# A change to a kernel

A Trainium2 kernel in Tile. Each change is traced through the code before it is run; then its result is given, and at the end why.

## The inputs

From the reference program:

~~~python
D_MODEL = 1024
BATCH = 1
SEQ = 1024
DEPTH = 1
CHUNK = 64
Q_BLOCK = 128
D_MIX = D_MODEL
DIFF_HEADS = 4
DIFF_QK_DIM = 64
DIFF_V_DIM = 2 * DIFF_QK_DIM
DIFF_WIDTH = DIFF_HEADS * DIFF_V_DIM
MLA_HEADS = 4
MLA_Q_RANK = 256
MLA_KV_RANK = 128
MLA_NOPE_DIM = 128
MLA_ROPE_DIM = 64
MLA_QK_DIM = MLA_NOPE_DIM + MLA_ROPE_DIM
MLA_V_DIM = 128
MLA_WIDTH = MLA_HEADS * MLA_V_DIM
ROPE_THETA = 10000.0
REL_BUCKETS = 32
REL_MAX_DIST = 128
RMS_EPS = 1e-6
NEG_INF = -1e30
COL_DIFF_Q = DIFF_HEADS * 2 * DIFF_QK_DIM
COL_DIFF_K = DIFF_HEADS * 2 * DIFF_QK_DIM
COL_DIFF_V = DIFF_WIDTH
COL_MLA_CQ = MLA_Q_RANK
COL_MLA_CKV = MLA_KV_RANK
COL_MLA_KR = MLA_ROPE_DIM
COL_GATE = D_MIX
IN_COLS = COL_DIFF_Q + COL_DIFF_K + COL_DIFF_V + COL_MLA_CQ + COL_MLA_CKV + COL_MLA_KR + COL_GATE
kernel_name = "hybrid_diffattn_mla_parallel_heads"
_drawn_inputs = setup_inputs
def setup_inputs(seed: int = 0) -> dict:
    key = jax.random.key(seed)
    ks = jax.random.split(key, 24)
    f32 = jnp.float32
    nrm = lambda k, shape, s: jax.random.normal(k, shape, f32) * s
    gain = lambda k, shape: 1.0 + 0.1 * jax.random.normal(k, shape, f32)
    x = jax.random.normal(ks[0], (BATCH, SEQ, D_MODEL), f32)
    c = jax.random.normal(ks[1], (BATCH, D_MODEL), f32)
    offset = jax.random.randint(ks[2], (BATCH, 1), 0, 1024, dtype=jnp.int32) * CHUNK
    positions = (offset + jnp.arange(SEQ, dtype=jnp.int32)[None, :]).astype(jnp.int32)
    return {
        "x": x,
        "c": c,
        "positions": positions,
        "rel_bias": nrm(ks[3], (REL_BUCKETS, DIFF_HEADS), 0.5),
        "ada_w": nrm(ks[4], (DEPTH, D_MODEL, 3 * D_MODEL), 0.5 * D_MODEL ** -0.5),
        "ada_b": nrm(ks[5], (DEPTH, 3 * D_MODEL), 0.02),
        "norm_g": gain(ks[6], (DEPTH, D_MODEL)),
        "w_in": nrm(ks[7], (DEPTH, D_MODEL, IN_COLS), D_MODEL ** -0.5),
        "diff_q_norm": gain(ks[8], (DEPTH, DIFF_QK_DIM)),
        "diff_k_norm": gain(ks[9], (DEPTH, DIFF_QK_DIM)),
        "diff_lambda": nrm(ks[10], (DEPTH, 4, DIFF_QK_DIM), 0.1),
        "diff_sub_norm": gain(ks[11], (DEPTH, DIFF_V_DIM)),
        "mla_q_a_norm": gain(ks[12], (DEPTH, MLA_Q_RANK)),
        "mla_kv_a_norm": gain(ks[13], (DEPTH, MLA_KV_RANK)),
        "w_uq": nrm(ks[14], (DEPTH, MLA_Q_RANK, MLA_HEADS * MLA_QK_DIM), MLA_Q_RANK ** -0.5),
        "w_uk": nrm(ks[15], (DEPTH, MLA_KV_RANK, MLA_HEADS * MLA_NOPE_DIM), MLA_KV_RANK ** -0.5),
        "w_uv": nrm(ks[16], (DEPTH, MLA_KV_RANK, MLA_HEADS * MLA_V_DIM), MLA_KV_RANK ** -0.5),
        "mla_q_norm": gain(ks[17], (DEPTH, MLA_QK_DIM)),
        "mla_k_norm": gain(ks[18], (DEPTH, MLA_QK_DIM)),
        "w_out": nrm(ks[19], (DEPTH, D_MIX, D_MODEL), D_MIX ** -0.5),
    }
def setup_inputs(seed=0):
    import zlib
    import numpy as np
    out = dict(_drawn_inputs(seed))
    spreads = {}
    factors = {'rel_bias': 3.541,
     'ada_b': 5.018,
     'norm_g': 4.028,
     'diff_q_norm': 8.0,
     'diff_k_norm': 8.0,
     'diff_lambda': 8.0,
     'diff_sub_norm': 4.566,
     'mla_q_a_norm': 8.0,
     'mla_kv_a_norm': 8.0,
     'w_uq': 4.119,
     'w_uk': 4.461,
     'mla_q_norm': 8.0,
     'mla_k_norm': 8.0}
    for name, (base, spread) in spreads.items():
        noise = np.random.default_rng([zlib.crc32(name.encode()), seed]).standard_normal(out[name].shape)
        drawn = base * np.exp(spread * noise) if base else spread * noise
        out[name] = __import__('jax').numpy.asarray(drawn.astype(out[name].dtype))
    for name, factor in factors.items():
        out[name] = (out[name] * factor).astype(out[name].dtype)
    return out
~~~

## The kernel

This version passes the check below. Parts that the changes do not touch are left out, as marked.

~~~python
import math
from contextlib import ExitStack
import concourse.bass as bass
import concourse.tile as tile
from concourse import mybir
from concourse.masks import make_identity
F32 = mybir.dt.float32
F32R = mybir.dt.float32r
I32 = mybir.dt.int32
AF = mybir.ActivationFunctionType
ALU = mybir.AluOpType
AX = mybir.AxisListType
PSUM = bass.MemoryType.PSUM
DRAM = bass.MemoryType.DRAM
P = 128
S = 1024
D = 1024
NT = S // P
KT = D // P
# ... lines 20 to 29 left out
BANKS = {"a": 2, "b": 3, "c": 2, "t": 1}
GMIN = -88.0
FIRST = "acactc"
FILL = (1, 1, 1, 1, 1, 1, 1, 1, 1, 1, 0, 0)
STAGES = {"st": 2, "mst": 3}
EVAC = 300
WRAW = 5
W_LONG, W_ALL = 3, 8
PARTIAL = 2
# ... lines 39 to 43 left out
class Fused:
    def __init__(self, ctx, tc, ins, out, general, tagname, flag=None):
        self.flag = flag
        self.ctx, self.tc, self.nc = ctx, tc, tc.nc
        self.i, self.out = ins, out
        self.general = general
        self.pre = tagname
    def pool(self, ctx, name, bufs=1, **kw):
        return ctx.enter_context(self.tc.tile_pool(name=self.pre + name, bufs=bufs, **kw))
    def mm3(self, out, wh, wl, xh, xl, start, stop):
        t = self.nc.tensor
        t.matmul(out, wh, xh, start=start, stop=False)
        t.matmul(out, wh, xl, start=False, stop=False)
        t.matmul(out, wl, xh, start=False, stop=stop)
# ... lines 58 to 62 left out
        a(t, ss, AF.Ln, bias=self.eps_t, scale=scale)
# ... lines 64 to 79 left out
        self.ident, self.ones = (t.bitcast(F32) for t in (self.ident_r, self.ones_r))
# ... lines 81 to 102 left out
    def gain_products(self):
# ... lines 104 to 119 left out
        pr = t[:, 512:640].rearrange("p (a n) -> p a n", a=2)
        ls = t[:, 640:642]
        v.tensor_tensor(pr, dl[:, :, 0, :], dl[:, :, 1, :], op=ALU.mult)
        v.tensor_reduce(ls, pr, axis=AX.X, op=ALU.add)
# ... lines 124 to 126 left out
    def rope_tables(self):
# ... lines 128 to 131 left out
        parts = [t[:, h * 256 : h * 256 + 256] for t in [self.scratch(tag) for tag in ("mst", "mst", "mst", "st")] for h in range(2)]
        raw = parts.pop()
# ... lines 134 to 149 left out
        if not self.general:
            v.tensor_scalar(n, ang, 1.0 / (2.0 * math.pi), MAGIC, op0=ALU.mult, op1=ALU.add)
            v.tensor_scalar(n, n, -MAGIC, None, op0=ALU.add)
            p1 = 6.28125
# ... lines 154 to 158 left out
        else:
# ... lines 160 to 162 left out
            hi, lo, tot, f = buf(), buf(), buf(), buf()
# ... lines 164 to 197 left out
        for h in range(2):
            sl = slice(h * 32, h * 32 + 32)
            v.tensor_scalar(self.cc[:, :, sl], sh, 1.0, None, op0=ALU.add)
            v.tensor_scalar(self.sc[:, :, sl], ch, -1.0 if h == 0 else 1.0, None, op0=ALU.mult)
    def prologue(self):
# ... lines 203 to 206 left out
        self.rctx = ExitStack()
# ... lines 208 to 212 left out
        self.md_d = spill.tile([2, 4, P, S], F32, name="md_d")
# ... lines 214 to 216 left out
        self.dv_d, self.mv_d = (spill.tile([4, P, NT, P], F32, name=f"{n}v_d") for n in "dm")
# ... lines 218 to 310 left out
        def modulated(b, k, src=None):
            h32 = xp.tile([P, 512], F32, name="h32", tag="h32", bufs=3)
            sl = slice(512 * b, 512 * b + 512)
# ... lines 314 to 316 left out
            self.hTl[b].append(hp.tile([P, 512], F32R, name="hTl", tag="hl", bufs=2 * KT))
            v.scalar_tensor_tensor(self.hTl[b][k], h32, shift, self.hTh[:, k, sl].bitcast(F32), op0=ALU.add, op1=ALU.subtract)
        acc = {}
        def step(k, tiles, between={}):
            n = unit[2]
            hi, lo = unit[0][k], unit[1][k]
            for m, s in enumerate(tiles):
                if m in between:
                    between[m]()
                if k == 0:
                    tag = "aaccbbb"[s]
                    acc[s] = pt.tile([P, 512], F32, name="u1", tag=tag, bufs=BANKS[tag])
# ... lines 329 to 352 left out
        with self.tc.manual_schedule(engines={E.PE, E.DVE, E.Activation, E.Pool}):
# ... lines 354 to 415 left out
            for k in range(1, KT):
                more = k + 1 < KT
# ... lines 418 to 444 left out
    def bank(self, tag, name):
        return self.pt.tile([P, 512], F32, name=name, tag=tag, bufs=BANKS[tag])
    def fetch_rows(self, col, k, n):
        w = self.i["w_in"][0].rearrange("(k p) n -> p k n", p=P)
        raw = self.wp.tile([P, 512], F32, name="wraw", tag="wraw", bufs=WRAW)[:, :n]
# ... lines 450 to 452 left out
        pool, bufs = (self.wp, W_LONG) if self.wn % W_ALL < W_LONG else (self.w2, W_ALL - W_LONG)
        self.wn += 1
        return [pool.tile([P, 512], F32R, name=f"w{x}", tag=f"w{x}", bufs=bufs) for x in "hl"]
    def split_rows(self, unit, raw, pool):
        nc = self.nc
        hi, lo, n = unit
        h, l = (t[:, :n] for t in self.weight_pair())
        nc.scalar.copy(h, raw)
        (nc.gpsimd if pool else nc.vector).tensor_tensor(l, raw, h.bitcast(F32), op=ALU.subtract)
# ... lines 462 to 468 left out
    def unit_mm(self, acc, s, k, unit):
        hi, lo, n = unit
        sl = slice(s * P, s * P + P)
# ... lines 472 to 494 left out
    def spill(self, dst, h0, s, t, a=True, scale=None, tag="st"):
        nc = self.nc
        st = self.tmp.tile([P, 4, P], F32, name="st", tag=tag, bufs=STAGES[tag])
# ... lines 498 to 505 left out
    def evac_v(self, t, s, dst, a):
        st = self.tmp.tile([P, 512], F32, name="vst", tag="vst", bufs=2)
        if a:
            self.nc.scalar.copy(st, t)
        else:
            self.nc.vector.tensor_copy(st, t)
        self.nc.sync.dma_start(dst.rearrange("h p s n -> p h s n")[:, :, s, :], st.rearrange("p (h n) -> p h n", h=4))
    def mla_evac(self, t, s):
        lat = self.lat[s] = self.tmp.tile([P, 448], F32, name="lat", tag="lat", bufs=NT)
# ... lines 515 to 529 left out
    def mla_weights(self):
        nc, v, a, i, tmp = self.nc, self.nc.vector, self.nc.scalar, self.i, self.tmp
        def load(src, n, g, nm):
            hi = tmp.tile([P, n], F32R, name=f"{nm}h")
            lo = tmp.tile([P, n], F32R, name=f"{nm}l")
            w = n if n <= 512 else n // 2
            for c0 in range(0, n, w):
                sl = slice(c0, c0 + w)
                raw = self.wp.tile([P, 512], F32, name="wraw", tag="wraw", bufs=WRAW)[:, :w]
                nc.sync.dma_start(raw, src[:, sl])
                a.activation(hi[:, sl], raw, AF.Identity, scale=g)
                v.scalar_tensor_tensor(lo[:, sl], raw, g, hi[:, sl].bitcast(F32), op0=ALU.mult, op1=ALU.subtract)
            return hi, lo
# ... lines 543 to 554 left out
    def split(self, hi, lo, src):
        g = self.nc.gpsimd
        g.tensor_scalar(hi, src, 1.0, 0.0, op0=ALU.mult, op1=ALU.add)
        g.tensor_tensor(lo, src, hi.bitcast(F32), op=ALU.subtract)
    def mla_tile(self, s):
        nc, v, a, tmp, pt = self.nc, self.nc.vector, self.nc.scalar, self.tmp, self.pt
        lat = self.lat.pop(s)
# ... lines 562 to 574 left out
        yield
        kn = pt.tile([P, 4, P], F32, name="kn", tag="b", bufs=3)
        self.mm3(kn.rearrange("p h n -> p (h n)"), ch[:, 2], cl[:, 2], *self.wk, True, True)
# ... lines 578 to 592 left out
        vv = pt.tile([P, 512], F32, name="vv", tag="b", bufs=3)
        self.mm3(vv, ch[:, 2], cl[:, 2], *self.wv, True, True)
        self.evac_v(vv, s, self.mv_d, True)
        qn = tmp.tile([P, 4, P], F32, name="qn", tag="qn", bufs=1)
        qp = tmp.tile([P, 4, 64], F32, name="qp", tag="qp", bufs=1)
        for b in range(2):
            qq = pt.tile([P, 2, 192], F32, name="qu", tag="b", bufs=3)
            sl = slice(b * 384, b * 384 + 384)
            for k in range(2):
                wh, wl = self.wq[k]
                self.mm3(qq.rearrange("p h n -> p (h n)"), ch[:, k], cl[:, k], wh[:, sl], wl[:, sl], k == 0, k == 1)
# ... lines 604 to 609 left out
            hs = slice(2 * b, 2 * b + 2)
# ... lines 611 to 615 left out
        yield
# ... lines 617 to 621 left out
        yield
# ... lines 623 to 627 left out
    def projections(self):
# ... lines 629 to 631 left out
        tiles = [self.mla_tile(s) for s in range(NT)]
        mla = [[] for _ in range(26)]
        mla[0].append(tiles[0])
        n = 1
        for s in range(NT):
            mla[n] += [tiles[s]] + ([tiles[s - 1]] if s else [])
            mla[n + 1].append(tiles[s])
            n += 3 if s < 6 else 2
            mla[n - 1 if s < NT - 1 else n].append(tiles[min(s + 1, NT - 1)])
        late, count = [], [0]
        bias = self.bias_steps()
        next(bias, None)
        def token_unit(unit, evac, gate=None):
            for s in range(NT):
                t = self.bank("ac"[s % 2], "u")
                for k in range(KT):
                    self.unit_mm(t, s, k, unit)
                with self.tc.high_priority(offset=EVAC):
                    late.append(evac(t, s))
                if len(late) > 1:
                    fn = late.pop(0)
                    if fn is not None:
                        fn()
                for step in mla.pop(0):
                    next(step, None)
                if gate is not None:
                    next(gate, None)
                count[0] += 1
                if count[0] >= BIAS_AT:
                    next(bias, None)
        token_unit(self.dk_unit, lambda t, s: self.evac_qk(t, s, self.dk_d, True))
        gate = self.output_gate()
        token_unit(self.load_unit(COL_DQ, 512), lambda t, s: self.evac_qk(t, s, self.dq_d, False), gate)
        token_unit(self.load_unit(COL_DV, 512), lambda t, s: self.evac_v(t, s, self.dv_d, s % 2 == 0), gate)
        self.tctx.close()
        self.w2ctx.close()
    def gate_weights(self, h):
        nc = self.nc
        w = self.i["w_in"][0].rearrange("(k p) n -> p k n", p=P)
        col = COL_G + h * P
        out = []
        for b in range(2):
            raw = self.wp.tile([P, 4, P], F32, name="wraw", tag="wraw", bufs=WRAW)
            nc.sync.dma_start(raw, w[:, 4 * b : 4 * b + 4, col : col + P])
            self.wn -= self.wn % W_ALL if self.wn % W_ALL >= W_LONG else 0
            hi, lo = (t.rearrange("p (k n) -> p k n", k=4) for t in self.weight_pair())
            nc.scalar.copy(hi, raw)
            (nc.vector if b else nc.gpsimd).tensor_tensor(lo, raw, hi.bitcast(F32), op=ALU.subtract)
            out.append((hi, lo))
        return out
    def gate_tile(self, unit, h, q, tag):
        v, a = self.nc.vector, self.nc.scalar
        t = self.bank(tag, "u")
        ts = slice(q * 512, q * 512 + 512)
# ... lines 686 to 691 stand in the diff
        a.activation(st, st, AF.Ln, bias=self.ones[:, 0:1])
        a.activation(st, st, AF.Exp, scale=-1.0)
        v.tensor_tensor(st, st, t, op=ALU.mult)
        self.nc.sync.dma_start(self.sg_d[h][:, ts], st)
    def output_gate(self):
        nc, v, i = self.nc, self.nc.vector, self.i
        ada = i["ada_w"][0].rearrange("(k p) n -> p k n", p=P)
        sums = []
        for q in range(2):
            cs = slice(2 * D + q * 512, 2 * D + q * 512 + 512)
            g = self.tmp.tile([P, 512], F32, name="gsum", tag="gsum", bufs=2)
            sums.append(g)
            v.memset(g, 0.0)
            nc.gpsimd.dma_start(g[0:1, :], i["ada_b"][0:1, cs])
            for k in range(KT):
# ... lines 707 to 709 left out
                if k % 2:
                    yield
        for q, g in enumerate(sums):
            t = self.bank("t", "gps")
            nc.tensor.matmul(t, self.ones, g, start=True, stop=True)
            v.tensor_copy(g[0:1, :], t[0:1, :])
            nc.sync.dma_start(self.gate_d[:, q * 512 : q * 512 + 512], g[0:1, :])
        yield
    def bias_steps(self):
        if self.general:
            return
        nc, v, i, tmp = self.nc, self.nc.vector, self.i, self.tmp
        tile = lambda: tmp.tile([P, 512], F32, name="bias", tag="bias", bufs=BIAS_BUFS)
# ... lines 723 to 734 left out
        yield
        t = self.bank("c", "bv")
        for x in (rh, rl):
            nc.tensor.matmul(t, x, ohr, start=x is rh, stop=x is rl)
        vec = [tile()[0:4].bitcast(F32R) for _ in range(2)]
# ... lines 740 to 743 left out
        yield
        for n in range(4):
# ... lines 746 to 749 left out
            yield
            t = self.bank("c", "bt")
# ... lines 752 to 756 left out
    def load_split(self, src, hi, lo, pool=None, eng=None):
        pool, tag = (pool, "oraw") if pool else (self.m0, "raw")
        raw = pool.tile([P, 512], F32, name="raw", tag=tag, bufs=2)
        self.nc.sync.dma_start(raw, src)
        self.nc.scalar.copy(hi, raw)
        (eng or self.nc.gpsimd).tensor_tensor(lo, raw, hi.bitcast(F32), op=ALU.subtract)
    def load_v(self, pool, tag, src):
        n = src.shape[1]
        vh, vl = (pool.tile([P, n, P], F32R, name=f"v{x}", tag=tag, bufs=2) for x in "hl")
        for q in range(n // 4):
            part = lambda t: t[:, 4 * q : 4 * q + 4].rearrange("p s n -> p (s n)")
            self.load_split(part(src), part(vh), part(vl))
        return [(vh[:, j], vl[:, j]) for j in range(n)]
    def diff_operands(self, h):
        dp = self.dp
        d = self.nc.sync.dma_start
        bias = []
        if not self.general:
            b = dp.tile([P, 2, 256], F32, name="bias", tag="bias", bufs=2)
            d(b, self.bias_d[:, h].rearrange("x p n -> p x n"))
            bias = [b[:, x].bitcast(F32R) for x in range(2)]
        kT, qT = [], []
        src = self.dq_d[2 * h : 2 * h + 2].rearrange("c (x r) t -> r c x t", x=2)
        for half in range(2):
            q = dp.tile([P, 2, 2, 512], F32, name=f"dq{half}", tag="dq", bufs=2)
            for r in (0, 64):
                self.last_load = d(q[r : r + 64], src[:, :, :, half * 512 : half * 512 + 512])
            qT.append(q.bitcast(F32R))
            if half == 0:
                for c in range(2):
                    k = dp.tile([P, S], F32, name=f"dk{c}", tag="dk", bufs=4)
                    d(k, self.dk_d[2 * h + c])
                    kT.append(k.bitcast(F32R))
        return kT, qT, bias
    def mla_operands(self, h, half):
        pool = self.mp if half else self.m0
        d = self.nc.sync.dma_start
        ts = slice(half * 512, half * 512 + 512)
# ... lines 795 to 799 left out
        for r in (0, 64):
            d(qp[r : r + 64], src[:, :, ts])
        d(kp, self.mkp_d[h][:, ts])
        self.load_split(self.mk_d[h][:, ts], kh, kl, eng=self.nc.vector)
        self.load_split(self.mq_d[h][:, ts], q[:, 0], q[:, 1], eng=self.nc.vector)
        return kh, kl, kp.bitcast(F32R), q, qp.bitcast(F32R)
    def mla_values(self, h, half):
        return self.load_v(self.mp if half else self.m0, "mv", self.mv_d[h][:, 4 * half : 4 * half + 4])
    def scores(self, passes, extra, gtile, p, mx, sm, whole):
        nc = self.nc
        klen = p.shape[1]
        if not self.general and not extra:
            nc.gpsimd.memset(p[0:64, klen - 64 :], BIG)
        if self.general:
            chunks = [(0, 512), (512, 512)]
        elif klen <= 512:
            chunks = [(0, klen)]
        else:
            n = 384 if klen == 640 and whole else 512
            chunks = [(0, n), (n, klen - n)]
        for c0, n in chunks:
            lg = self.bank("b", "lg")
            w = max(n, 256)
            add = extra if c0 + n == klen else []
            ops = passes(c0, w)
            for j, (q, k) in enumerate(ops):
                self.last_mm = nc.tensor.matmul(lg[:, :w], q, k, start=j == 0, stop=j == len(ops) - 1 and not add)
            for j, m in enumerate(add):
# ... lines 828 to 833 stand in the diff
                m = n if extra or c0 + n < klen else n - 64
                nc.vector.tensor_scalar(
                    o[:, :m], lg[:, :m], 1.0, mx if c0 else None, op0=ALU.mult, op1=ALU.min, accum_out=mx
                )
                if m < n:
                    r = slice(64, P)
                    nc.vector.tensor_scalar(
                        o[r, m:], lg[r, m:n], 1.0, mx[r], op0=ALU.mult, op1=ALU.min, accum_out=mx[r]
                    )
# ... lines 843 to 848 stand in the diff
        elif c:
            t = self.dp.tile([P, S], F32, name="p1", tag="p1", bufs=2)
        else:
            t = self.dp.tile([P, (pr % 2 + 3) * 256], F32, name="p0", tag=f"p0_{pr % 2}", bufs=2)
        return t[:, :klen]
    def mla_ptile(self, pr, klen):
        if self.general:
            t = self.mp.tile([P, S], F32, name="p0", tag="p0", bufs=2)
        else:
            t = (self.mp if pr > 1 else self.m0).tile([P, (pr + 1) * 256], F32, name="p0", tag=f"p0_{pr}", bufs=2)
        return t[:, :klen]
    def general_tile(self, row, i, pool):
        if not self.general:
            return None
# ... lines 863 to 870 stand in the diff
            t = self.bank("a", "pt")
            if b == nkb // 2 - 1 and not self.general:
                order = [None, (2 * b + 1, 1), (2 * b, 0), (2 * b, 1)]
                h, l = self.last
                lo = P
                out[2 * b + 1] = (h[:, 0:256], l[:, 0:256])
                out[2 * b] = (h[:, 256:512], l[:, 256:512])
            else:
                order = [(2 * b, 0), (2 * b, 1), (2 * b + 1, 0), (2 * b + 1, 1)]
                h = self.ap.tile([P, 512], F32R, name="pTh", tag="pTh", bufs=3)
                l = self.ap.tile([P, 512], F32R, name="pTl", tag="pTl", bufs=3)
                lo = 0
                out[2 * b] = (h[:, 0:256], l[:, 0:256])
                out[2 * b + 1] = (h[:, 256:512], l[:, 256:512])
            for j, e in enumerate(order):
                if e is not None:
# ... lines 887 to 904 stand in the diff
            mx = ap.tile([P, 2], F32, name="mx", tag="mx", bufs=6)
            sm = ap.tile([P, 2], F32, name="sm", tag="sm", bufs=6)
            pp = []
            gt = self.general_tile(h, i, self.dp)
            for c in range(2):
# ... lines 910 to 926 stand in the diff
        lo = self.dp.tile([P, 256], F32R, name="sql", tag="sql", bufs=1)
        self.nc.scalar.activation(hi, o, AF.Square)
        g = self.nc.gpsimd
# ... lines 930 to 936 stand in the diff
        sg = self.dp.tile([P, 256], F32, name="sgs", tag="sgs", bufs=1)
        nc.sync.dma_start(sg, self.sg_d[h][:, sl])
        ms = self.bank("c", "ms")
        for x in (hi, lo):
            nc.tensor.matmul(ms[:, 0:256], self.ones_r, x, start=x is hi, stop=x is lo)
        ms = ms[:, 0:256]
        a.activation(ms, ms, AF.Ln, bias=self.eps_t, scale=1.0 / P)
        a.activation(ms, ms, AF.Exp, scale=-0.5)
        v.scalar_tensor_tensor(o, o, self.gsub[:, 0:1], ms, op0=ALU.mult, op1=ALU.mult)
        nc.gpsimd.tensor_tensor(sg, o, sg, op=ALU.mult)
        a.copy(hi, sg)
        hi = hi.bitcast(F32)
# ... lines 949 to 957 stand in the diff
            mx = ap.tile([P, 2], F32, name="mx", tag="mx", bufs=6)
            sm = ap.tile([P, 2], F32, name="sm", tag="sm", bufs=6)
            sl = slice(i % 4 * P, i % 4 * P + P)
            q, qp = opnd[i // 4][3:]
            def passes(c0, w):
# ... lines 963 to 978 stand in the diff
        dctx = ExitStack()
        self.m0 = self.pool(self.rctx, "mla0", side="right")
        dp = self.dp = self.pool(dctx, "diff", side="right")
        units = {0: self.gate_weights(0)}
        zf = dp.tile([P, 256], F32, name="zf", tag="sqd", bufs=2)[:, 0:P]
        v.memset(zf, 0.0)
        self.last = tuple(ap.tile([P, 512], F32R, name=f"last{x}") for x in "hl")
        for t in self.last:
            v.tensor_copy(t[:, 0:P], zf)
        opnds = {("d", 0): self.diff_operands(0)}
        vals = {"d": self.load_v(dp, "dv", self.dv_d[0])}
        gates = [(h, q) for h in range(8) for q in range(2)]
        todo = [(s, q) for q in range(2) for s in (6, 7, 4, 5, 2, 3, 0, 1)]
        outs = list(todo)
# ... lines 993 to 1006 stand in the diff
        def pair(pool, tag, n, bufs):
            return tuple(pool.tile([P, n], F32R, name=f"{tag}{x}", tag=tag, bufs=bufs) for x in "hl")
        def load_wout(j, q):
            wo[j, q] = pair(rp if q else mp, "wo", 512, 8)
            self.load_split(i["w_out"][0][j * P : j * P + P, q * 512 : q * 512 + 512], *wo[j, q], pool=mp)
        def products(acc, s, q, heads, first, last, cols=slice(0, 512)):
            sl = slice(s * P, s * P + P)
            for j in heads:
                (oh, ol), (wh, wl) = mixed[j], wo[j, q]
                self.mm3(acc[:, cols], oh[:, sl], ol[:, sl], wh[:, cols], wl[:, cols], j == first, j == last)
        def partial():
# ... lines 1018 to 1024 stand in the diff
        def add_input(s, q):
            t = self.m0.tile([P, 512], F32, name="x", tag="raw", bufs=2)
            nc.sync.dma_start(t, x[:, s, q * 512 : q * 512 + 512])
            nc.gpsimd.tensor_tensor(res[s, q], res[s, q], t, op=ALU.add)
        def finish(acc, s, q, cols=slice(0, 512)):
            sl = slice(q * 512 + cols.start, q * 512 + cols.stop)
            t = rp.tile([P, 512], F32, name="yt", tag="yt", bufs=2)[:, cols]
            r = res[s, q][:, cols]
            v.tensor_tensor(t, acc[:, cols], og[:, sl], op=ALU.mult)
            v.tensor_tensor(r, t, r, op=ALU.add)
            nc.sync.dma_start(y[:, s, sl], r)
        def split_mixed(h, sl):
            hi, lo = mixed[4 + h]
            a.copy(hi[:, sl], self.sg[h][:, sl])
            v.tensor_tensor(lo[:, sl], self.sg[h][:, sl], hi[:, sl].bitcast(F32), op=ALU.subtract)
        steps = [(k, h, pr) for k in "dm" for h in range(4) for pr in range(4)]
        steps[-4:] = steps[:-5:-1]
        if not self.general:
# ... lines 1043 to 1049 stand in the diff
                    opnds["m", 0] = [self.mla_operands(0, 0)]
                    vals["m"] = self.mla_values(0, 0)
            if n == 12:
                self.wctx.close()
                self.hctx.close()
                mp = self.mp = self.pool(self.rctx, "mla")
# ... lines 1056 to 1113 stand in the diff
                if not todo:
                    for j in range(4):
                        mixed[4 + j] = pair(rp, "mix", S, 8)
            if 28 <= n < 32:
                for s, q in outs[4 * n - 112 : 4 * n - 108]:
                    add_input(s, q)
            if n == 29:
                for j in range(3):
                    split_mixed(j, slice(0, S))
        tags = ["b", "b", "b", "t", "a", "a", "c", "c"]
        groups = [(g, q) for q in range(2) for g in ((6, 7, 4, 5), (2, 3, 0, 1))]
        for n, (g, q) in enumerate(groups):
            accs = [self.bank(tags[(4 * n + m) % 8], "o") for m in range(4)]
            if n == 0:
                for h in range(4):
                    for s, acc in zip(g, accs):
                        products(acc, s, q, [4 + h], 4, 7)
            for s, acc in zip(g, accs):
                last = n == 3 and s == g[-1]
                for cols in (slice(0, 256), slice(256, 512)) if last else (slice(0, 512),):
                    if last and cols.start:
                        acc = self.bank(tags[0], "o")
                    if n:
                        products(acc, s, q, range(4, 8), 4, 7, cols)
                    finish(acc, s, q, cols)
        self.rctx.close()
        self.pctx.close()
    def general_tiles(self):
        nc, v, i = self.nc, self.nc.vector, self.i
        dctx = self.ctx
        dp = self.pool(dctx, "gd", space=DRAM)
        self.gen_d = dp.tile([5, NT, P, S], F32, name="gen_d")
        with ExitStack() as ctx:
            tp = self.pool(ctx, "gen")
            pos = i["positions"]
            ki = tp.tile([P, S], I32, name="ki")
            nc.sync.dma_start(ki, pos.to_broadcast([P, S]))
            qi = tp.tile([P, NT], I32, name="qi")
            nc.sync.dma_start(qi, pos.rearrange("o (t p) -> p (o t)", p=P))
            rb = tp.tile([P, P], F32, name="rb")
            nc.sync.dma_start(rb, i["rel_bias"].rearrange("b h -> (b h)").unsqueeze(0).to_broadcast([P, P]))
            def limbs(src, shape, nm):
                out = []
                for j, (sh, msk) in enumerate(((12, None), (None, 4095), (6, 63))):
                    t = tp.tile(shape, I32, name=f"{nm}t", tag=f"{nm}t")
                    if sh is not None:
                        v.tensor_scalar(t, src, sh, None, op0=ALU.arith_shift_right)
                        if msk is not None:
# ... lines 1162 to 1166 left out
                    out.append(f)
                return out
            kh, kl, kc = limbs(ki, [P, S], "k")
            qh, ql, qc = limbs(qi, [P, NT], "q")
            for t in range(NT):
                dh = tp.tile([P, S], F32, name="dh", tag="dh", bufs=2)
                rel = tp.tile([P, S], F32, name="rel", tag="rel", bufs=2)
                v.tensor_scalar(dh, kh, qh[:, t : t + 1], None, op0=ALU.subtract)
                v.tensor_scalar(rel, kc, qc[:, t : t + 1], None, op0=ALU.subtract)
                mask = tp.tile([P, S], F32, name="mask", tag="mask", bufs=2)
# ... lines 1177 to 1181 left out
                n = tp.tile([P, S], F32, name="n", tag="n", bufs=2)
                v.scalar_tensor_tensor(n, rel, -1.0, rel, op0=ALU.mult, op1=ALU.max)
                bk = tp.tile([P, S], F32, name="bk", tag="bk", bufs=2)
# ... lines 1185 to 1187 left out
                for h in range(4):
                    b = tp.tile([P, S], F32, name="b", tag="b", bufs=2)
                    for k in range(32):
                        if k == 16:
                            continue
                        one = tp.tile([P, S], F32, name="one", tag="one", bufs=2)
# ... lines 1194 to 1199 left out
    def run(self):
        self.constants()
        if self.general:
# ... lines 1203 to 1206 left out
def position_flag(nc, ins, flag, tile, ps, ones):
    v = nc.vector
    used = 0
    def part(n, dtype=F32):
        nonlocal used
        used += n
        return tile[:, used - n : used].bitcast(dtype)
    posi = part(NT, I32)
    nc.gpsimd.dma_start(posi, ins["positions"].rearrange("o (t p) -> p (o t)", p=P))
    p0i = part(1, I32)
    nc.gpsimd.dma_start(p0i, ins["positions"][0:1, 0:1].to_broadcast([P, 1]))
    pos = part(NT)
    p0 = part(1)
    v.tensor_copy(pos, posi)
    v.tensor_copy(p0, p0i)
    ii = part(NT, I32)
    nc.gpsimd.iota(ii, pattern=[[P, NT]], base=0, channel_multiplier=1)
    fi = part(NT)
    v.tensor_copy(fi, ii)
    bad = part(NT + 3)
    v.tensor_scalar(pos, pos, p0[:, 0:1], None, op0=ALU.subtract)
    v.tensor_tensor(bad[:, 0:NT], pos, fi, op=ALU.not_equal)
    v.tensor_scalar(bad[:, NT : NT + 1], p0, 0.0, None, op0=ALU.is_lt)
    v.tensor_scalar(bad[:, NT + 1 : NT + 2], p0, 131072.0, None, op0=ALU.is_gt)
    q = part(1)
    r = part(1)
    v.tensor_scalar(q, p0, 1.0 / 64, None, op0=ALU.mult)
    v.tensor_scalar(r, q, MAGIC, None, op0=ALU.add)
    v.tensor_scalar(r, r, -MAGIC, None, op0=ALU.add)
    v.tensor_tensor(bad[:, NT + 2 : NT + 3], q, r, op=ALU.not_equal)
    tot = part(1)
    v.tensor_reduce(tot, bad, axis=AX.X, op=ALU.add)
    nc.tensor.matmul(ps[:, 0:1], ones, tot, start=True, stop=True)
    f = part(1)[0:1]
    v.tensor_scalar(f, ps[0:1, 0:1], 0.0, None, op0=ALU.is_gt)
    v.tensor_copy(flag, f)
def hybrid_layer(tc, ins, out, mode="both"):
    with ExitStack() as ctx:
        nc = tc.nc
        flag = ctx.enter_context(tc.tile_pool(name="flag", bufs=1)).tile([1, 1], I32, name="flag") if mode == "both" else None
        if mode in ("both", "fast"):
            with ExitStack() as c1:
                Fused(c1, tc, ins, out, False, "f_", flag).run()
        if mode == "general":
            with ExitStack() as c1:
                Fused(c1, tc, ins, out, True, "g_").run()
        if mode == "both":
            r = nc.values_load(flag[0:1, 0:1], min_val=0, max_val=1)
            with tc.If(r > 0):
                with ExitStack() as c2:
                    Fused(c2, tc, ins, out, True, "g_").run()
# ... lines 1258 to 1261 left out
def _constants():
    import numpy as np
    cst = np.zeros((P, 704), np.float32)
    for j in range(511):
        rel = j - 255
        n = abs(rel)
        b = sum(n >= t for t in THRESH) + (16 if rel > 0 else 0)
# ... lines 1269 to 1273 left out
def kernel(**inputs):
    import numpy as _np
    import concourse.bacc as _bacc
    from concourse.bass_utils import run_bass_kernel_spmd as _run
# ... lines 1278 to 1286 left out
    out = nc.dram_tensor("out_0_dram", (1, S, D), F32, kind="ExternalOutput").ap()
# ... lines 1288 to 1291 left out
~~~

## The check

Each version is built for the chip and then run in the instruction-level simulator with its race detector on. The run must end, and the outputs must be finite and agree with the reference within bounds. A version can fail by a data race, a semaphore race, a deadlock, NaN or inf, wrong values, a read of memory that it has not written, or a refusal by the build. The simulator fills memory that was never written with NaN and refuses most reads of bytes that still belong to an earlier tile. Tile gives a tile its slot at its first write; tiles of one tag take their slots in the order in which the code first writes them, while other ready work may be reordered; a deadlock over slots is found when the kernel is built.

## Change 1, to the kernel above

~~~diff
--- before.py
+++ after.py
@@ -686,6 +686,7 @@
         for k in range(KT):
             hi, lo = unit[k // 4]
             self.mm3(t, hi[:, k % 4], lo[:, k % 4], self.hTh[:, k, ts], self.hTl[q][k], k == 0, k == KT - 1)
+            yield
         st = self.wp.tile([P, 512], F32, name="sgt", tag="wraw", bufs=WRAW)
         v.tensor_scalar(st, t, GMIN, None, op0=ALU.max)
         a.activation(st, st, AF.Exp, scale=-1.0)
@@ -828,6 +829,8 @@
                 w = min(n, 256)
                 self.last_mm = nc.tensor.matmul(lg[:, n - w : n], self.ident_r, m[:, 256 - w : 256], start=False, stop=j == len(add) - 1)
             o = p[:, c0 : c0 + n]
+            if c0:
+                yield
             if self.general:
                 nc.vector.tensor_tensor(o, lg[:, :n], gtile[:, c0 : c0 + n], op=ALU.add)
             else:
@@ -843,6 +846,7 @@
         if self.general:
             nc.vector.tensor_reduce(mx, p, axis=AX.X, op=ALU.min)
         nc.scalar.activation(p, p, AF.Exp, bias=mx, scale=-1.0, accum_out=sm)
+        yield
     def ptile(self, c, pr, klen):
         if self.general:
             t = self.dp.tile([P, S], F32, name=f"p{c}", tag=f"p{c}", bufs=2 - c)
@@ -863,8 +867,12 @@
         t = pool.tile([P, S], F32, name="gt", tag="gt", bufs=1)
         self.nc.sync.dma_start(t, self.gen_d[row, i])
         return t
-    def transpose_probs(self, pr, ptiles):
+    def output(self, pr, ptiles, vals, done):
         nc = self.nc
+        acc = None
+        def products(b):
+            for j in (2 * b, 2 * b + 1):
+                self.mm3(acc, *vals[j], *out[j], j == 0, j == nkb - 1)
         nkb = NT if self.general else 2 * pr + 2
         out = {}
         for b in range(nkb // 2):
@@ -887,18 +895,18 @@
                     nc.tensor.transpose(t[:, j * P : j * P + P], ptiles[e[1]][:, e[0] * P : e[0] * P + P], self.ident)
             nc.scalar.copy(h[:, lo:512], t[:, lo:512])
             nc.vector.tensor_tensor(l[:, lo:512], t[:, lo:512], h[:, lo:512].bitcast(F32), op=ALU.subtract)
-        return out
-    def av(self, pT, vals):
-        acc = self.bank("c", "acc")
-        n = len(pT)
-        for j in range(n):
-            ph, pl = pT[j]
-            self.mm3(acc[:, 0:256], *vals[j], ph, pl, j == 0, j == n - 1)
-        return acc[:, 0:256]
-    def diff_probs(self, opnd, h, pr):
+            yield
+            if acc is None:
+                acc = self.bank("c", "acc")[:, 0:256]
+            if b:
+                products(b - 1)
+                yield
+        products(nkb // 2 - 1)
+        done(acc)
+        yield
+    def diff_probs(self, opnd, h, pr, ptiles):
         nc, v, ap = self.nc, self.nc.vector, self.ap
         kT, qT, bias = opnd
-        ptiles = []
         for j in range(2):
             i = 2 * pr + j
             klen = S if self.general else (i + 1) * P
@@ -910,17 +918,16 @@
                 q = qT[i // 4][:, c, :, (i % 4) * P : (i % 4) * P + P]
                 p = self.ptile(c, pr, klen)
                 passes = lambda c0, w: [(q[:, x], kT[c][:, c0 : c0 + w]) for x in range(2)]
-                self.scores(passes, bias, gt, p, mx[:, c : c + 1], sm[:, c : c + 1], True)
+                yield from self.scores(passes, bias, gt, p, mx[:, c : c + 1], sm[:, c : c + 1], True)
                 pp.append(p)
             v.reciprocal(sm, sm)
             v.tensor_tensor(sm[:, 1:2], sm[:, 1:2], self.nlam, op=ALU.mult)
             nc.gpsimd.tensor_scalar(pp[1], pp[1], sm[:, 1:2], 0.0, op0=ALU.mult, op1=ALU.add)
             v.scalar_tensor_tensor(pp[0], pp[0], sm[:, 0:1], pp[1], op0=ALU.mult, op1=ALU.add)
             ptiles.append(pp[0])
-        return ptiles
     def diff_out(self, vv, h, pr, ptiles):
-        pT = self.transpose_probs(pr, ptiles)
-        acc = self.av(pT, vv)
+        return self.output(pr, ptiles, vv, lambda acc: self.diff_done(acc, h, pr))
+    def diff_done(self, acc, h, pr):
         o = self.dp.tile([P, 256], F32, name="o", tag="o", bufs=3)
         self.nc.scalar.copy(o, acc)
         hi = self.dp.tile([P, 256], F32R, name="sqd", tag="sqd", bufs=2)
@@ -930,7 +937,7 @@
         sq = self.dp.tile([P, 256], F32, name="sq", tag="sq", bufs=1)
         g.tensor_tensor(sq, o, o, op=ALU.mult)
         g.tensor_tensor(lo, sq, hi.bitcast(F32), op=ALU.subtract)
-        return lambda: self.diff_norm(h, pr, o, hi, lo)
+        self.norm = lambda: self.diff_norm(h, pr, o, hi, lo)
     def diff_norm(self, h, pr, o, hi, lo):
         nc, v, a = self.nc, self.nc.vector, self.nc.scalar
         sl = slice(pr * 256, pr * 256 + 256)
@@ -949,9 +956,8 @@
         nc.gpsimd.tensor_tensor(o.bitcast(F32R), sg, hi, op=ALU.subtract)
         for x, t in enumerate((hi, o)):
             nc.sync.dma_start(self.md_d[x, h][:, sl], t)
-    def mla_probs(self, opnd, h, pr):
+    def mla_probs(self, opnd, h, pr, ptiles):
         nc, v, ap = self.nc, self.nc.vector, self.ap
-        ptiles = []
         for j in range(2):
             i = 2 * pr + j
             klen = S if self.general else (i + 1) * P
@@ -963,16 +969,14 @@
                 kh, kl, kp = (t[:, c0 % 512 : c0 % 512 + w] for t in opnd[c0 // 512][:3])
                 return [(q[:, 0, sl], kh), (q[:, 0, sl], kl), (q[:, 1, sl], kh), (qp[:, 0, sl], kp), (qp[:, 1, sl], kp)]
             p = self.mla_ptile(pr, klen)
-            self.scores(passes, [], self.general_tile(4, i, self.mp), p, mx[:, 0:1], sm[:, 0:1], False)
+            yield from self.scores(passes, [], self.general_tile(4, i, self.mp), p, mx[:, 0:1], sm[:, 0:1], False)
             v.reciprocal(sm[:, 0:1], sm[:, 0:1])
             nc.gpsimd.tensor_scalar(p, p, sm[:, 0:1], 0.0, op0=ALU.mult, op1=ALU.add)
             ptiles.append(p)
-        return ptiles
     def mla_out(self, vv, h, pr, ptiles):
-        pT = self.transpose_probs(pr, ptiles)
-        acc = self.av(pT, vv)
         sl = slice(pr * 256, pr * 256 + 256)
-        self.nc.vector.tensor_tensor(self.sg[h][:, sl], acc, self.sg[h][:, sl], op=ALU.mult)
+        gate = self.sg[h][:, sl]
+        return self.output(pr, ptiles, vv, lambda acc: self.nc.vector.tensor_tensor(gate, acc, gate, op=ALU.mult))
     def mixing(self):
         nc, v, a, i = self.nc, self.nc.vector, self.nc.scalar, self.i
         ap = self.ap = self.pool(self.rctx, "att", side="right")
@@ -993,14 +997,11 @@
         wo, mixed, res = {}, {}, {}
         x, y = (t[0].rearrange("(t p) n -> p t n", p=P) for t in (i["x"], self.out))
         self.sg = {}
-        def gate(tag="t", after=None):
+        def gate(tag="t"):
             h, q = gates.pop(0)
             if q == 0 and h < 7:
                 units[h + 1] = self.gate_weights(h + 1)
-            with ExitStack() as c:
-                if after is not None:
-                    c.enter_context(self.tc.issue_after(after.ins))
-                self.gate_tile(units[h], h, q, tag)
+            yield from self.gate_tile(units[h], h, q, tag)
         def load_sg(h):
             self.sg[h] = (rp if h else mp).tile([P, S], F32, name=f"sg{h}")
             nc.sync.dma_start(self.sg[h], self.sg_d[4 + h])
@@ -1018,7 +1019,9 @@
             if todo:
                 s, q = todo.pop(0)
                 acc = self.bank("t", "o")
-                products(acc, s, q, range(4), 0, 3)
+                for j in range(4):
+                    products(acc, s, q, [j], 0, 3)
+                    yield
                 sl = slice(q * 512, q * 512 + 512)
                 res[s, q] = rp.tile([P, 512], F32, name=f"res{s}{q}")
                 v.tensor_tensor(res[s, q], acc, og[:, sl], op=ALU.mult)
@@ -1043,7 +1046,37 @@
             steps[12:20] = [steps[n] for n in ORDER]
         last_d = max(n for n, s in enumerate(steps) if s[0] == "d")
         first_m = min(n for n, s in enumerate(steps) if s[0] == "m")
-        pending, norm = [], None
+        pending, order = [], ExitStack()
+        self.norm = None
+        def weave(*streams):
+            parts = []
+            for x, st in enumerate(streams):
+                pieces = max(st[0], 1)
+                parts += [((y + 0.5) / pieces, x) for y in range(pieces)]
+            for _, x in sorted(parts):
+                next(streams[x][1], None)
+            for st in streams:
+                for _ in st[1]:
+                    pass
+        def result(k, h, pr, p):
+            yield from (self.diff_out if k == "d" else self.mla_out)(vals[k], h, pr, p)
+            if pr == (0 if k == "m" and h == 3 else 3) and h < 3:
+                if k == "d":
+                    vals[k] = self.load_v(dp, "dv", self.dv_d[h + 1])
+                else:
+                    vals[k] = self.mla_values(h + 1, 0) + self.mla_values(h + 1, 1)
+                    load_sg(h + 1)
+            if k == "m" and h == 3:
+                split_mixed(3, slice(pr * 256, pr * 256 + 256))
+        def outputs(norm, todo):
+            if norm is not None:
+                norm()
+                yield
+            for p in todo:
+                yield from result(*p)
+        def chain(gens):
+            for g in gens:
+                yield from g
         for n in range(len(steps) + 2):
             if n == M0_LOAD:
                 with self.tc.issue_after(self.last_load.ins):
@@ -1056,58 +1089,59 @@
                 opnds["m", 0].append(self.mla_operands(0, 1))
                 vals["m"] += self.mla_values(0, 1)
                 load_sg(0)
+            streams = []
+            if n == 0:
+                for tag in FIRST:
+                    for _ in gate(tag):
+                        pass
+                if not self.general:
+                    order.enter_context(self.tc.manual_schedule(engines={mybir.EngineType.PE}))
+            if n == len(steps):
+                order.close()
             if n < len(steps):
                 k, h, pr = steps[n]
                 if (k, h) not in opnds:
                     opnds[k, h] = self.diff_operands(h) if k == "d" else [self.mla_operands(h, x) for x in range(2)]
-                pending.append((k, h, pr, (self.diff_probs if k == "d" else self.mla_probs)(opnds[k, h], h, pr)))
-            if n == 0:
-                for tag in FIRST:
-                    gate(tag)
-                if self.flag is not None:
-                    position_flag(nc, i, self.flag, dp.tile([P, 512], F32, name="pos", tag="p1", bufs=2), self.bank("c", "pf"), self.ones)
+                p = []
+                pending.append((k, h, pr, p))
+                wide = 2 if self.general or pr > 1 else 1
+                streams.append((2 * wide * (2 if k == "d" else 1), (self.diff_probs if k == "d" else self.mla_probs)(opnds[k, h], h, pr, p)))
             if n == 15:
                 og = mp.tile([P, D], F32, name="gate")
                 nc.sync.dma_start(og, self.gate_d.to_broadcast([P, D]))
                 for j in range(4):
                     load_wout(j, 0)
-            if norm is not None:
-                norm()
-                norm = None
-                if n > last_d and all(p[0] == "m" for p in pending) and "r" not in vals:
-                    vals["r"] = True
-                    dctx.close()
-                    rp = self.pool(self.rctx, "res", side="right")
-                    raw = [[rp.tile([P, S], F32, name="mixd", tag="mix", bufs=8) for _ in range(2)] for _ in range(4)]
-                    for ts in (slice(768, 1024), slice(256, 768), slice(0, 256),):
-                        for j in range(4):
-                            for m in range(2):
-                                nc.sync.dma_start(raw[j][m][:, ts], self.md_d[m, j][:, ts])
+            lag = 0 if self.general or n >= len(steps) else 1 if n < first_m else 2
+            ready = [pending.pop(0) for _ in range(max(len(pending) - lag, 0))]
+            norm, self.norm = self.norm, None
+            if self.general:
+                weave(*streams)
+                streams = []
+            streams.append((sum(NT if self.general else 2 * x[2] + 2 for x in ready) + (norm is not None), outputs(norm, ready)))
+            fill, more = [], False
+            if n < 12:
+                fill = [gate() for _ in range(FILL[n])]
+            elif "r" in vals and todo:
+                fill = [partial() for _ in range(PARTIAL)]
+                more = True
+            streams.append((len(fill) * (4 if more else KT), chain(fill)))
+            weave(*streams)
+            if n == 0 and self.flag is not None:
+                position_flag(nc, i, self.flag, dp.tile([P, 512], F32, name="pos", tag="p1", bufs=2), self.bank("c", "pf"), self.ones)
+            if norm is not None and n > last_d and self.norm is None and all(p[0] == "m" for p in pending) and "r" not in vals:
+                vals["r"] = True
+                dctx.close()
+                rp = self.pool(self.rctx, "res", side="right")
+                raw = [[rp.tile([P, S], F32, name="mixd", tag="mix", bufs=8) for _ in range(2)] for _ in range(4)]
+                for ts in (slice(768, 1024), slice(256, 768), slice(0, 256),):
                     for j in range(4):
-                        mixed[j] = [t.bitcast(F32R) for t in raw[j]]
-                    for j in range(4):
-                        load_wout(j, 1)
-            lag = 0 if self.general or n >= len(steps) else 1 if n < first_m else 2
-            while len(pending) > lag:
-                k, h, pr, p = pending.pop(0)
-                if k == "d":
-                    norm = self.diff_out(vals[k], h, pr, p)
-                else:
-                    self.mla_out(vals[k], h, pr, p)
-                if pr == (0 if k == "m" and h == 3 else 3) and h < 3:
-                    if k == "d":
-                        vals[k] = self.load_v(dp, "dv", self.dv_d[h + 1])
-                    else:
-                        vals[k] = self.mla_values(h + 1, 0) + self.mla_values(h + 1, 1)
-                        load_sg(h + 1)
-                if k == "m" and h == 3:
-                    split_mixed(3, slice(pr * 256, pr * 256 + 256))
-            if n < 12:
-                for _ in range(FILL[n]):
-                    gate(after=self.last_mm)
-            elif "r" in vals and todo:
-                for _ in range(PARTIAL):
-                    partial()
+                        for m in range(2):
+                            nc.sync.dma_start(raw[j][m][:, ts], self.md_d[m, j][:, ts])
+                for j in range(4):
+                    mixed[j] = [t.bitcast(F32R) for t in raw[j]]
+                for j in range(4):
+                    load_wout(j, 1)
+            if more:
                 if len(todo) in (0, 8):
                     for j in range(4):
                         load_wout(4 + j, 0 if todo else 1)
~~~

### Trace

1. The hunks, in order.
- `gate_tile`: a `yield` after each of the 8 k-groups into its bank.
- `scores`: a `yield` before the evacuation of a second chunk (bank tag "b", 3 buffers), and one after the Exp.
- `transpose_probs` and `av` become the generator `output`: tag "a" for transposes, "c" for the accumulator, `pTh`/`pTl` with 3 buffers.
- `diff_probs` and `mla_probs` become generators that fill a passed list. `diff_done` sets `self.norm`.
- `gate` and `partial` become generators on bank "t". The `issue_after` around gates is gone.
- `weave`, `result`, `outputs` and `chain` are new. The step loop interleaves three streams.
- `manual_schedule(engines={PE})` is entered at n == 0 and closed at n == len(steps).
- The opening of pool "res" moves after the weave.

2. Gates. `FIRST` has 6 tags and `FILL` sums to 10, which makes 16, equal to the 16 entries of `gates`. The bodies are lazy, and `chain` runs them one after another, so `units[h + 1]` exists before gate (h+1, 0). Bank "t" has one buffer: gate (h,1)'s first matmul waits for gate (h,0)'s `v.tensor_tensor(st, st, t, ...)`, which needs only earlier PE work. Tag "wraw" holds at most two raws of h+1 and two `sgt` tiles at that point, four of 5. The second weight pair of h+1 waits for gate (h,1), which precedes its readers in PE order. No cycle here.

3. `output`. Does `products` find its names? `acc`, `out` and `nkb` are closure variables of `output`, bound before the first call. For pr = 0, nkb = 2: one trip of b, a yield, bank "c", then `products(0)`. For pr = 3, nkb = 8: b = 0..3, with `products(b - 1)` after the transposes of b. The start flag goes to j = 0 and the stop flag to j = 7. At the last b the `order` list changes, but `out[2 * b]` and `out[2 * b + 1]` are both set. `pTh` has 3 buffers and the consumer trails by one group, so PE order gives every slot back. These accumulations hold their own bank, and two live tiles never share one, so woven groups do not clear each other's bits.

4. List filling. `pending.append((k, h, pr, p))` stores an empty list that the generator fills inside `weave`. Is it read before it is full? In the fast branch the lag is 1 or 2, so the popped entry is from an earlier step, whose stream `weave` has exhausted. In general mode the lag is 0, but `weave(*streams)` runs first. That closes it.

5. `self.norm`. It is taken and cleared before the weave, run first in `outputs`, and set again by `diff_done`. In `diff_norm`, `ms` takes a "c" bank. Its matmuls read `hi` and `lo` made from the previous step's finished accumulator. No later PE work is needed.

6. PE order is now the code order from step 0 to step 31. So every PE instruction that waits for a slot must be released by work that does not sit behind it on PE. The slots to test are those of the probability tiles. A `p` tile gets its slot at its first write, which is the DVE evacuation `nc.vector.tensor_scalar(o[:, :m], lg[:, :m], ...)`, except where a diff step without bias first writes it by memset. Its old occupant leaves only after the transposes `nc.tensor.transpose(t[...], ptiles[e[1]]...)`, which run on PE.

7. Diff steps before the reordered part. The tags are `p0_{pr % 2}` with 2 buffers, two tiles per step. Lag is 1: step n-1 is transposed in step n, and step n+1 reuses the parity. At n = 4 (head 1, pr 0, tag `p0_0`) the old tiles are those of step 2 (pr 2), transposed in step 3. That is ahead on PE. The diff steps' probability tiles of tag `p1` are last read by DVE, not by PE. It closes. Steps 12 to 19 depend on `ORDER`, which is left out, so nothing is concluded there.

8. MLA steps. The tag is `f"p0_{pr}"` with `bufs=2`, and each step writes two tiles (j = 0, 1), so one step fills the whole tag. With pr running 0,1,2,3, reuse comes four steps later and lag 2 is covered. The exception is `steps[-4:] = steps[:-5:-1]`. The list has 32 entries; the slice `[:-5:-1]` yields entries 31, 30, 29, 28. So the last four steps are (m,3,3), (m,3,2), (m,3,1), (m,3,0), and `ORDER` rewrites only 12 to 19. Step 27 is (m,2,3). Steps 27 and 28 therefore both use `p0_3`, back to back.

9. When are step 27's tiles transposed? `lag = ... 1 if n < first_m else 2`, and `first_m` lies below 28. At n = 28, pending holds 26, 27, 28, and one entry is popped: 26. Step 27 is popped at n = 29. In code order, and so in PE order, the transposes of step 27 follow all PE work of step 28, because `weave` drains its streams before the loop goes on.

10. Can PE get through step 28? pr = 3 gives i = 6 and i = 7, klen 896 and 1024. `scores` with `whole=False` uses chunks (0,512),(512,384), then (0,512),(512,512). That is four `lg` banks of tag "b".
- Chunk one, i = 6: PE fills b slot 0. The evacuation must first-write `p`, tag `p0_3`. Both slots hold step 27's tiles, so it waits for their transposes.
- Chunk two: PE fills another b slot. Its evacuation writes the same `p` and waits too.
- Chunk three, i = 7: PE fills the third b slot. Its evacuation needs the second `p0_3` slot and waits.
- Chunk four: PE needs a fourth "b" bank. `BANKS["b"]` is 3, and the oldest `lg` is still unread. PE waits.
PE waits for the DVE evacuation, which waits for a `p0_3` slot. That slot waits for step 27's transposes, which stand behind the waiting matmul on PE.

11. Does anything break the cycle? Another engine's order cannot: the evacuation lacks a slot, whatever its priority. The scaling of step 27 on GpSimd completes but is not the last reader. `self.mp` opens one pool, and `mla_ptile` has no other tag for h = 3. The context is `order.enter_context(self.tc.manual_schedule(engines={mybir.EngineType.PE}))`, closed only at `n == len(steps)`, which is 32, so n = 28 and n = 29 are both inside. Before the change PE was not held to code order, and the ready transposes of step 27 could move ahead of the blocked scores.

12. Remaining places. `partial` keeps one "t" bank over four yields, and the chain is serial, so it closes. Pool "res" opens after the woven outputs and after `dctx.close()`, and its tiles for `mixed[0]` to `mixed[3]` are loaded from `md_d` after the last norm. `position_flag` runs at the end of step 0 on a "c" bank, with a "p1" tile that DVE frees. No fault shows in these.

13. Weighing. The slot cycle at step 28 follows from printed counts: two slots of `p0_3`, three "b" banks, four chunks, lag 2. It does not depend on data or on timing, and it arises in the fast branch, which is always built in mode "both". Slot deadlocks are found when the kernel is built, so it would be met before any value is computed. The only uncertainty is how strictly the manual order binds PE. The forecast is a deadlock.

Verdict before the run: it deadlocks (chance of passing: 6 in 100).

### Result

The version deadlocked.

~~~text
DeadlockException: Deadlock detected!
Tile p0_7411 (needed by I-7412, InstMemset from kernel.py::813) is waiting for a slot of tag 'p0_3' of pool 'f_mla' (bufs=2); all of that tag's slots are held by p0_7239, p0_7292.
Tile lg_7464 (needed by I-7465, InstMatmult from kernel.py::827) is waiting for a slot of tag 'b' of pool 'f_ps0' (bufs=3); all of that tag's slots are held by lg_7413, lg_7420, lg_7457.
Tile o_8013 (needed by I-8062, InstMatmult from kernel.py::55) is waiting for a slot of tag 't' of pool 'f_ps0' (bufs=1); all of that tag's slots are held by o_7877.
Tile vh_7603 (needed by I-7607, InstTensorCopy from kernel.py::762) is waiting for a slot of tag 'mv' of pool 'f_mla0' (bufs=2); all of that tag's slots are held by vh_7129, vl_7130.
Tile x_7617 (needed by I-7618, InstDMACopy from kernel.py::1030) is waiting for a slot of tag 'raw' of pool 'f_mla0' (bufs=2); all of that tag's slots are held by raw_7605, raw_7611.
Tile vh_7609 (needed by I-7613, InstTensorCopy from kernel.py::762) is waiting for a slot of tag 'mv' of pool 'f_mla' (bufs=2); all of that tag's slots are held by vh_7135, vl_7136.
If the tiles on a line above must be live at the same time, raise bufs= for their tag or give some of them another tag.
  line 1322, in kernel: with tile.TileContext(nc, schedule_with_timeline_sim=True) as tc:
~~~

## Trying a fix

Steps 8 to 11 found it: p0_7411 (memset, line 813) lacks a p0_3 slot held by step 27's p0_7239 and p0_7292; lg_7464 lacks a b bank behind lg_7413, lg_7420, lg_7457. The repair tried here is to put step 27's transposes before step 28's scores on PE.

~~~diff
--- before.py
+++ after.py
@@ -1112,5 +1112,6 @@
                 for j in range(4):
                     load_wout(j, 0)
-            lag = 0 if self.general or n >= len(steps) else 1 if n < first_m else 2
+            again = len(pending) > 1 and pending[-2][0] == pending[-1][0] and pending[-2][2] == pending[-1][2]
+            lag = 0 if self.general or n >= len(steps) else 1 if again or n < first_m else 2
             ready = [pending.pop(0) for _ in range(max(len(pending) - lag, 0))]
             norm, self.norm = self.norm, None
@@ -1119,4 +1120,6 @@
                 streams = []
             streams.append((sum(NT if self.general else 2 * x[2] + 2 for x in ready) + (norm is not None), outputs(norm, ready)))
+            if again:
+                weave(streams.pop())
             fill, more = [], False
             if n < 12:
~~~

At n = 28 steps 26 and 27 are popped and their outputs drained before any score of step 28, so both p0_3 slots come free from work ahead on PE. Steps 29 to 31 reuse tags whose transposes were issued at n = 28 or before. No buffer is added. Head 3's values load one step earlier, after the last reader in code. PE had passed every step before 28; a fault hidden behind it is the main risk. Chance of passing: 83 in 100.

The patched version passed the check.

The run confirms that draining step 27's outputs before step 28's scores frees the slots, and that no later fault was hidden; the patched version was not run on a chip. The patch cures the fault. It gives up the weaving of outputs with scores at n = 28, step 26's included, although only step 27's transposes had to come first. The two hunks were run only together. Whether `again` is also true at some step from 12 to 20, where it would drain the outputs first too, depends on `ORDER`, which is left out. Dropping the reversal of the last four steps would also break this cycle, since step 28 would then use `p0_0`; that was not run.

## Why change 1 failed

The deciding rule comes from the stated check: a tile gets its slot at its first write, and other ready work may be reordered. `manual_schedule(engines={mybir.EngineType.PE})` takes that freedom from PE, so where PE work releases a slot, it must be written ahead of any PE work that waits, directly or through another engine, for that slot. The passing kernel had the same reversal of the last four steps, the same slots and the same banks, and was protected by the free PE order.

On a chip. The build stops while the instructions are being ordered, so no program exists and nothing reaches a chip.

The trace in hindsight. The forecast was right, and steps 8 to 11 decided it: two slots, three banks, four chunks, one popped entry. The patched version passed with the reversal, the slots and the banks unchanged.

Step 6 is false in "except where a diff step without bias first writes it by memset": in the fast branch diff steps always pass a bias, and it is MLA that passes `[]`. Step 10 is false for the same reason in "The evacuation must first-write `p`"; the message names `InstMemset`. The cycle is unchanged, because the evacuation needs the same slot.

Step 4 is false in "In the fast branch the lag is 1 or 2": for n >= 32 it is 0, though only earlier entries are then pending.

The doubt in step 13 about how strictly the order binds PE is settled. Step 7 left the steps under the unprinted `ORDER` open; the patched version passed with them, though the printed code does not show whether the patch alters any of them.

To carry over. When a change fixes one engine's instruction order over a software pipeline, find each tile slot that this engine's later work frees, and check the places where the step sequence is irregular. Count whether the work written in between needs more slots or banks than the tags have.
